# A change to a kernel

A Trainium2 kernel in Tile. Each change is traced through the code before it is run; then its result is given, and at the end why.

## The inputs

From the reference program:

~~~python
D_MODEL = 1024
BATCH = 1
SEQ = 512
DEPTH = 1
GRID_W = 64
CTX_LEN = 256
EPS = 1e-6
N_MOD = 6
SSD_EXPAND = 2
D_SSD = SSD_EXPAND * D_MODEL
SSD_HEADDIM = 64
SSD_HEADS = D_SSD // SSD_HEADDIM
SSD_GROUPS = 4
SSD_HPG = SSD_HEADS // SSD_GROUPS
SSD_STATE = 128
SSD_CONV = 3
SSD_CHUNK = 128
D_BC = SSD_GROUPS * SSD_STATE
D_XBC = D_SSD + 2 * D_BC
DT_MIN = 1e-3
DT_MAX = 1e-1
ATT_HEADS = 16
ATT_KV_HEADS = 4
ATT_GROUP = ATT_HEADS // ATT_KV_HEADS
ATT_HEADDIM = 64
WINDOW = 128
ATT_BLOCK = 128
D_Q = ATT_HEADS * ATT_HEADDIM
D_KV = ATT_KV_HEADS * ATT_HEADDIM
ROPE_BASE = 10000.0
D_FF = 2816
FFN_CONV = 3
N_BRANCH = 2
Z0 = 0
XBC0 = Z0 + D_SSD
DT0 = XBC0 + D_XBC
Q0 = DT0 + 2 * SSD_HEADS
K0 = Q0 + D_Q
V0 = K0 + D_KV
G0 = V0 + D_KV
D_IN = G0 + N_BRANCH * D_MODEL
kernel_name = 'hybrid_ssd_swa_convffn_dit_block'
_drawn_inputs = setup_inputs
def setup_inputs(seed: int = 0) -> dict:
    key = jax.random.key(seed)
    ks = jax.random.split(key, 24)
    f32 = jnp.float32
    def nrm(k, shape, scale):
        return jax.random.normal(k, shape, f32) * scale
    dt0 = jnp.exp(jax.random.uniform(ks[10], (DEPTH, 2, SSD_HEADS), f32,
                                     math.log(DT_MIN), math.log(DT_MAX)))
    return {
        'x': nrm(ks[0], (BATCH, SEQ, D_MODEL), 1.0),
        'c': nrm(ks[1], (BATCH, D_MODEL), 1.0),
        'ctx': nrm(ks[2], (BATCH, CTX_LEN, D_MODEL), 1.0),
        'c_ctx': nrm(ks[3], (D_MODEL,), 1.0),
        'w_mod': nrm(ks[4], (DEPTH, D_MODEL, N_MOD * D_MODEL), 0.5 * D_MODEL ** -0.5),
        'b_mod': nrm(ks[5], (DEPTH, N_MOD * D_MODEL), 0.01),
        'norm1_g': 1.0 + nrm(ks[6], (DEPTH, D_MODEL), 0.05),
        'norm2_g': 1.0 + nrm(ks[7], (DEPTH, D_MODEL), 0.05),
        'w_in': nrm(ks[8], (DEPTH, D_MODEL, D_IN), D_MODEL ** -0.5),
        'ssd_conv_w': nrm(ks[9], (DEPTH, SSD_CONV, D_XBC), SSD_CONV ** -0.5),
        'ssd_conv_b': nrm(ks[11], (DEPTH, D_XBC), 0.01),
        'ssd_dt_bias': dt0 + jnp.log(-jnp.expm1(-dt0)),
        'ssd_a_log': jnp.log(jax.random.uniform(ks[12], (DEPTH, 2, SSD_HEADS), f32, 1.0, 16.0)),
        'ssd_d': 1.0 + nrm(ks[13], (DEPTH, SSD_HEADS), 0.1),
        'ssd_norm_g': 1.0 + nrm(ks[14], (DEPTH, D_SSD), 0.05),
        'w_o_ssd': nrm(ks[15], (DEPTH, D_SSD, D_MODEL), D_SSD ** -0.5),
        'w_o_att': nrm(ks[16], (DEPTH, D_Q, D_MODEL), D_Q ** -0.5),
        'att_sink': nrm(ks[17], (DEPTH, ATT_HEADS), 0.5),
        'w_out': nrm(ks[18], (DEPTH, D_MODEL, D_MODEL), D_MODEL ** -0.5),
        'w_up': nrm(ks[19], (DEPTH, D_MODEL, 2 * D_FF), D_MODEL ** -0.5),
        'ffn_conv_w': nrm(ks[20], (DEPTH, FFN_CONV, 2 * D_FF), FFN_CONV ** -0.5),
        'ffn_conv_b': nrm(ks[21], (DEPTH, 2 * D_FF), 0.01),
        'w_down': nrm(ks[22], (DEPTH, D_FF, D_MODEL), D_FF ** -0.5),
        'final_g': 1.0 + nrm(ks[23], (D_MODEL,), 0.05),
    }
def setup_inputs(seed=0):
    import zlib
    import numpy as np
    out = dict(_drawn_inputs(seed))
    spreads = {}
    factors = {'ctx': 3.87,
     'b_mod': 5.243,
     'norm1_g': 4.355,
     'norm2_g': 3.575,
     'ssd_conv_b': 23.441,
     'ssd_d': 55.552,
     'ssd_norm_g': 6.632,
     'att_sink': 8.0,
     'ffn_conv_b': 8.0}
    for name, (base, spread) in spreads.items():
        noise = np.random.default_rng([zlib.crc32(name.encode()), seed]).standard_normal(out[name].shape)
        drawn = base * np.exp(spread * noise) if base else spread * noise
        out[name] = __import__('jax').numpy.asarray(drawn.astype(out[name].dtype))
    for name, factor in factors.items():
        out[name] = (out[name] * factor).astype(out[name].dtype)
    return out
~~~

## The kernel

This version passes the check below. Parts that the changes do not touch are left out, as marked.

~~~python
from contextlib import ExitStack
import numpy as np
import concourse.bass as bass
import concourse.tile as tile
from concourse import bacc, bass_utils, mybir
from concourse._compat import with_exitstack
F32 = mybir.dt.float32
F32R = mybir.dt.float32r
U8 = mybir.dt.uint8
AF = mybir.ActivationFunctionType
ALU = mybir.AluOpType
AX = mybir.AxisListType
PSUM = bass.MemoryType.PSUM
DRAM = bass.MemoryType.DRAM
P = 128
D = 1024
L = 512
LC = 256
KT = D // P
EPS = 1e-6
NFF = 22
NEG = -1e30
V_BMOD = 0
V_N1 = 48
V_N2 = 56
V_FG = 64
V_SG = 72
V_CW = 88
V_CB = 160
V_FW = 184
V_FB = 316
NV = 360
def raw(ap):
    return ap.bitcast(F32)
# ... lines 35 to 64 left out
):
    nc = tc.nc
    V, S, G, T = nc.vector, nc.scalar, nc.gpsimd, nc.tensor
    cpool = ctx.enter_context(tc.tile_pool(name="cpool", bufs=1))
    wpool = ctx.enter_context(tc.tile_pool(name="wpool", bufs=2))
    hpool = ctx.enter_context(tc.tile_pool(name="hpool", bufs=1))
    tpool = ctx.enter_context(tc.tile_pool(name="tpool", bufs=2))
    dpool = ctx.enter_context(tc.tile_pool(name="dpool", bufs=1, space=DRAM))
    banks_ = {}
    def psum_pools(**sizes):
        if banks_:
            banks_["s"].close()
        s = banks_["s"] = ExitStack()
        for name, (n, w) in sizes.items():
            pool = s.enter_context(tc.tile_pool(name="p" + name, bufs=n, space=PSUM, reuse_waits="tile"))
            banks_[name] = pool, w
    def bank(name):
        pool, w = banks_[name]
        return pool.tile([P, 512 * w], F32, tag=name, name=name)
    psum_pools(acc=(3, 1), mis=(5, 1))
    ctx.callback(lambda: banks_["s"].close())
    def dump(name, ap):
        if dbg is not None and name in dbg:
            nc.sync.dma_start(dbg[name], ap)
    def accb():
        return bank("acc")
    def misb():
        return bank("mis")
    TMP = {"ta": 3, "tb": 2, "tc": 2, "te": 2, "tm": 1}
    def tmp(tag):
        return tpool.tile([P, 512], F32, tag=tag, name=tag, bufs=TMP[tag])
# ... lines 96 to 110 left out
    for i in range(24):
        src["x", i] = wx[i], 1024
    for i in range(2 * NFF):
        src["up", i] = wup[i], 1024
    def load_raw(key):
        a, n = src[key]
        r = wpool.tile([P, 1024], F32, tag="raw", name="wraw", bufs=3)
        nc.sync.dma_start(r[:, :n], a)
        return r, n
    def split(r, n, hi, lo):
        S.copy(hi[:, :n], r[:, :n])
        V.tensor_tensor(lo[:, :n], r[:, :n], raw(hi[:, :n]), ALU.subtract)
    def load(key):
        r, n = load_raw(key)
        if key[0] == "m":
            return r
        hi = wpool.tile([P, 1024], F32R, tag="whi", name="whi", bufs=2)
        lo = wpool.tile([P, 1024], F32R, tag="wlo", name="wlo", bufs=2)
        split(r, n, hi, lo)
        return hi, lo
    def run(prog, ahead=1):
        seq = [k for keys, _ in prog for k in keys]
        have, nload, nuse = {}, 0, 0
        for keys, fn in prog:
            nuse += len(keys)
            while nload < min(nuse + ahead, len(seq)):
                have[seq[nload]] = load(seq[nload])
                nload += 1
            fn(*[have.pop(k) for k in keys])
    def weave(a, b):
        r, n, m = [], len(a), len(b)
        for i in range(n):
            r.append(a[i])
            r += b[i * m // n : (i + 1) * m // n]
        return r
    BETWEEN = []
    def gemm(targets, w, nk=KT, m=P, k0=0, first=True, last=True, ks=None):
        hi, lo = w
        for k in range(nk) if ks is None else ks:
            wh, wl = hi[:, k * m : (k + 1) * m], lo[:, k * m : (k + 1) * m]
            a, b = first and k == 0, last and k == nk - 1
            for ps, xh, xl in targets:
                T.matmul(ps, wh, xh[:, k0 + k, :], start=a, stop=False)
                T.matmul(ps, wh, xl[:, k0 + k, :], start=False, stop=False)
            for ps, xh, xl in targets:
                T.matmul(ps, wl, xh[:, k0 + k, :], start=False, stop=b)
            if BETWEEN and k % 3 == 1:
                BETWEEN.pop(0)()
    ident = cpool.tile([P, P], F32, name="ident")
    vec = cpool.tile([P, NV], F32, name="vec")
    ccs = cpool.tile([P, KT, 2], F32, name="ccs")
    bcs = cpool.tile([P, 48], F32, name="bcs")
    nsink = cpool.tile([P, 16], F32, name="nsink")
    dtv = cpool.tile([64, 2], F32, name="dtv")
    sel = cpool.tile([P, P], U8, name="sel")
    ones = cpool.tile([P, P], F32, name="ones")
    rmsc = cpool.tile([P, 2], F32, name="rmsc")
    phalf = cpool.tile([P, 4], F32, name="phalf")
    csil = cpool.tile([P, KT, 2], F32, name="csil")
    half = cpool.tile([P, NV - V_CW], F32, name="half")
    a1 = cpool.tile([P, KT, 2], F32, name="a1")
    s1 = cpool.tile([P, KT, 2], F32, name="s1")
    bp1 = cpool.tile([P, KT], F32, name="bp1")
    mod2 = cpool.tile([P, 32], F32, name="mod2")
    ta_d = dpool.tile([8, P, L], F32, name="ta_d")
    ts_d = dpool.tile([8, P, L], F32, name="ts_d")
    zs_d = dpool.tile([16, P, L], F32, name="zs_d")
    ao_d = dpool.tile([8, P, L], F32, name="ao_d")
    yz_d = dpool.tile([16, P, L], F32, name="yz_d")
    cs_d = dpool.tile([64, L], F32, name="cs_d")
    tt_d = dpool.tile([64, 4], F32, name="tt_d")
    def col(base, i):
        return vec[:, base + i : base + i + 1]
    def hcol(base, i):
        return half[:, base - V_CW + i : base - V_CW + i + 1]
    def rms_sums(ps, part, nblk, c, first, last):
        for i in range(nblk):
            T.matmul(
                ps[:, i : i + 1], part[:, i * P : (i + 1) * P], rmsc[:, c : c + 1],
                start=first and i == 0, stop=last, skip_group_check=True,
            )
    def rms_root(ps, nblk, eps):
        rs = cpool.tile([P, 4], F32, tag="rs", name="rs", bufs=2)
        ms = cpool.tile([P, 4], F32, tag="ms", name="ms", bufs=2)
        V.tensor_scalar_add(ms[:, :nblk], ps[:, :nblk], eps)
        G.tensor_tensor(rs[:, :nblk], ms[:, :nblk], phalf[:, :nblk], ALU.pow)
        return rs
    def rms_spread(rs, nblk, late=False):
        pb = misb()
        for i in range(nblk):
            m = T.transpose(pb[:, i * P : (i + 1) * P], rs[:, i : i + 1].to_broadcast([P, P]), ident)
            if i == 0 and late:
                tc.keep_in_program_order(m)
        return pb
    def rms_finish(ps, nblk, eps):
        return rms_spread(rms_root(ps, nblk, eps), nblk)
    def rms_sums_of(parts, nblk, c, eps):
        ps = misb()
        for n, part in enumerate(parts):
            rms_sums(ps, part, nblk, c, n == 0, n == len(parts) - 1)
        return rms_root(ps, nblk, eps)
    def rms_scale(parts, nblk, c, eps):
        return rms_spread(rms_sums_of(parts, nblk, c, eps), nblk)
    def in_sbuf(pb, nblk, name):
        full = hpool.tile([P, nblk * P], F32, tag="rbc%d" % nblk, name=name)
        S.copy(full, pb[:, : nblk * P])
        return full
    hlh = hpool.tile([P, KT, L], F32R, tag="hlh", name="hlh")
    hll = hpool.tile([P, KT, L], F32R, tag="hll", name="hll")
    hch = hpool.tile([P, KT, LC], F32R, tag="hch", name="hch")
    hcl = hpool.tile([P, KT, LC], F32R, tag="hcl", name="hcl")
    LAT = lambda ps: (ps[:, :L], hlh, hll)
    CTX = lambda ps: (ps[:, :LC], hch, hcl)
    ssq = hpool.tile([P, L], F32, name="ssq")
    apool = ExitStack()
    ap = apool.enter_context(tc.tile_pool(name="apool", bufs=1))
    cosb = ap.tile([P, L], F32, name="cosb")
    sinb = ap.tile([P, L], F32, name="sinb")
    winm = ap.tile([P, 896], F32, name="winm")
    banks_first = {}
    with tc.tile_pool(name="spool", bufs=1) as sp:
        xs_ = sp.tile([P, KT, L], F32, name="xsb")
        xc_ = sp.tile([P, KT, LC], F32, name="xcb")
        csil32 = sp.tile([P, KT, 32], F32, name="csil32")
        sel2 = sp.tile([P, 2], F32, name="sel2")
        def load_mod(i):
            t = sp.tile([P, 4, 256], F32, tag="wm", name="wm", bufs=5)
            nc.sync.dma_start(t, wm1[i].rearrange("p (k c) -> p k c", k=4))
            return t
        def load_w0(j):
            r = sp.tile([P, 640], F32, tag="w0", name="w0", bufs=3)
            nc.sync.dma_start(r, w0[j])
            return r
# ... lines 244 to 256 left out
        V.memset(ones, 1.0)
        S.activation(csil, ccs, AF.Tanh, scale=0.5)
        V.scalar_tensor_tensor(csil, csil, 1.0, ccs, ALU.add, ALU.mult)
        V.tensor_scalar_mul(csil, csil, 0.5)
# ... lines 261 to 263 left out
        V.tensor_scalar_add(bp1, vec[:, V_BMOD + 8 : V_BMOD + 16], 1.0)
        pmod, pkc, pq0 = accb(), accb(), accb()
        def mod(j):
            for u in range(2):
                i = 2 * j + u
                w = mod_raw.pop(i) if i in mod_raw else load_mod(i)
                for k in range(4):
                    z = slice(32 * k, 32 * k + 32)
                    T.matmul(pmod[z, 0:256], csil32[:, 4 * u + k, :], w[:, k, :], start=u == 0, stop=u == 1)
            row = tmp("tm")[:, :256]
            S.copy(row, pmod[:, 0:256])
            for i in range(2):
                T.matmul(pmod[:, 256 + 2 * i : 258 + 2 * i], row[:, i * P : (i + 1) * P], sel2, start=True, stop=True)
            V.tensor_scalar(s1[:, j, :], pmod[:, 256:258], col(V_BMOD, j), None, ALU.add)
            V.tensor_scalar(a1[:, j, :], pmod[:, 258:260], bp1[:, j : j + 1], col(V_N1, j), ALU.add, ALU.mult)
        def rms_in(x_, q, n, name):
            for k in range(KT):
                if k == 0:
                    S.activation(q, x_[:, k, :], AF.Square)
                else:
                    sq = tmp(("ta", "tb")[k % 2])[:, :n]
                    S.activation(sq, x_[:, k, :], AF.Square)
                    V.tensor_tensor(q, q, sq, ALU.add)
            return in_sbuf(rms_scale([q], n // P, 0, EPS), n // P, name)
        r_l = rms_in(xs_, ssq, L, "r_l")
        mod(0)
        r_c = rms_in(xc_, tmp("te")[:, :LC], LC, "r_c")
        pk = [misb(), misb()]
        pv = [misb(), misb(), misb()]
        W0 = {}
        def norm(j):
            hi = sp.tile([P, 640], F32R, tag="w0h", name="w0h", bufs=2)
            lo = sp.tile([P, 640], F32R, tag="w0l", name="w0l", bufs=2)
            for i, (x_, r_, hh, hl) in enumerate(((xs_, r_l, hlh, hll), (xc_, r_c, hch, hcl))):
                a, s = a1[:, j, i : i + 1], s1[:, j, i : i + 1]
                xr = x_[:, j, :]
                V.scalar_tensor_tensor(xr, xr, a, r_, ALU.mult, ALU.mult)
                S.activation(hh[:, j, :], xr, AF.Identity, bias=s)
                V.scalar_tensor_tensor(hl[:, j, :], xr, s, raw(hh[:, j, :]), ALU.add, ALU.subtract)
                if i == 0:
                    split(w0_raw.pop(j), 640, hi, lo)
            W0[j] = hi, lo
        def products(j):
            hi, lo = W0.pop(j)
            st, en = j == 0, j == KT - 1
            def stat(c, po, hh, hl, st, en, **kw):
                wh, wl = hi[:, c * P : (c + 1) * P], lo[:, c * P : (c + 1) * P]
                T.matmul(po, wh, hh[:, j, :], start=st, stop=False, **kw)
                T.matmul(po, wh, hl[:, j, :], start=False, stop=False, **kw)
                T.matmul(po, wl, hh[:, j, :], start=False, stop=en, **kw)
            def vals(t, hh, hl, c0):
                wh, wl = hi[:, 384:640], lo[:, 384:640]
                a, b = hh[:, j, c0 : c0 + P], hl[:, j, c0 : c0 + P]
                po = pv[t // 2][:, (t % 2) * 256 : (t % 2) * 256 + 256]
                T.matmul(po, a, wh, start=st and t % 2 == 0, stop=False, skip_group_check=True)
                T.matmul(po, a, wl, start=False, stop=False, skip_group_check=True)
                T.matmul(po, b, wh, start=False, stop=en, skip_group_check=True)
# ... lines 321 to 348 left out
    def z_step(i):
        def fn(w):
            ps = accb()
            gemm([LAT(ps)], w)
            t = tmp("tb")
            S.activation(t, ps, AF.Tanh, scale=0.5)
            o = tmp("te")
            V.scalar_tensor_tensor(o, t, 1.0, ps, ALU.add, ALU.mult)
            nc.sync.dma_start(zs_d[i], o)
        return [("z", i)], fn
    def g_step(i):
        def fn(w):
            ps = accb()
            gemm([LAT(ps)], w)
            t = tmp("tb")
            S.activation(t, ps, AF.Tanh, scale=0.5)
            nc.sync.dma_start((ts_d if i < 8 else ta_d)[i % 8], t)
        return [("g", i)], fn
# ... lines 367 to 369 left out
        def fn(r):
            if kk == 0:
                macc[0] = tmp("tm")
            acc = macc[0]
            for u in range(2):
                k = 2 * kk + u
                sc = csil[:, k, 0:1]
                if k == 0:
                    V.tensor_scalar_mul(acc, r[:, 0:512], sc)
                else:
                    V.scalar_tensor_tensor(acc, r[:, u * 512 : u * 512 + 512], sc, acc, ALU.mult, ALU.add)
            if kk == 3:
                ps = misb()
                for c in range(4):
                    T.matmul(ps[:, c : c + 1], acc[:, c * P : (c + 1) * P], ones[:, 0:1], start=True, stop=True)
                z = slice(4 * cg, 4 * cg + 4)
                V.tensor_tensor(mod2[:, z], ps[:, 0:4], vec[:, V_BMOD + 16 + 4 * cg : V_BMOD + 20 + 4 * cg], ALU.add)
        return [("m", i)], fn
    a2pool = ExitStack()
    a2p = a2pool.enter_context(tc.tile_pool(name="a2pool", bufs=1, reuse_waits="tile"))
    att_pool = ExitStack()
    att = att_pool.enter_context(tc.tile_pool(name="attpool", bufs=1, side="right")).tile([P, 8, L], F32, name="att")
    khi = a2p.tile([P, 4, 768], F32R, name="khi")
    klo = a2p.tile([P, 4, 768], F32R, name="klo")
    vst = a2p.tile([P, 6, 4, P], F32R, name="vst")
    def rope(ps, scale):
        sw = tmp("ta")
        for d, s in ((0, 32), (32, 0), (64, 96), (96, 64)):
            S.activation(sw[d : d + 32, :], ps[s : s + 32, :], AF.Copy, scale=scale)
        r = tmp("tb")
        V.scalar_tensor_tensor(r, ps, scale, cosb, ALU.mult, ALU.mult)
        V.tensor_tensor(sw, sw, sinb, ALU.mult)
        V.tensor_tensor(r, r, sw, ALU.add)
        return r
    def split_k(r, t, lo, hi):
        n = hi - lo
        for u in range(2):
            a, j = 64 * u, 2 * t + u
            for b in (0, 64):
                S.copy(khi[b : b + 64, j, lo:hi], r[a : a + 64, :n])
                V.tensor_tensor(klo[b : b + 64, j, lo:hi], r[a : a + 64, :n], raw(khi[b : b + 64, j, lo:hi]), ALU.subtract)
    def keys(t):
        split_k(rope(pk[t], -0.125), t, 0, L)
        rc = tmp("tc")
        S.activation(rc[:, :LC], pkc[:, t * LC : (t + 1) * LC], AF.Copy, scale=-0.125)
        split_k(rc, t, L, 768)
    Q = {}
    def q_split(ps, t):
        r = rope(ps, 1.0)
        for u in range(2):
            a, b = 64 * u, 64 - 64 * u
            q = a2p.tile([P, L], F32R, tag="q", name="q", bufs=7)
            S.copy(q[a : a + 64, :], r[a : a + 64, :])
            V.tensor_tensor(q[b : b + 64, :], r[a : a + 64, :], raw(q[a : a + 64, :]), ALU.subtract)
            Q[2 * t + u] = q
    def values(t):
        pv_ = pv[t // 2][:, (t % 2) * 256 : (t % 2) * 256 + 256].rearrange("p (h d) -> p h d", h=4)
        S.copy(vst[:, t, :, 0:64], pv_)
        V.tensor_tensor(vst[:, t, :, 64:128], pv_, raw(vst[:, t, :, 0:64]), ALU.subtract)
    def q_step(t):
        def fn(w):
            ps = accb()
            gemm([LAT(ps)], w)
            q_split(ps, t)
        return [("q", t)], fn
# ... lines 435 to 443 left out
    def block(j, b):
        k0, k1 = max(b - 1, 0) * P, min(b + 2, 4) * P
# ... lines 446 to 450 left out
        mneg = a2p.tile([P, 4], F32, tag="mneg", name="mneg", bufs=2)
        den = a2p.tile([P, 4], F32, tag="den", name="den", bufs=2)
        pts = []
        for i in range(4):
# ... lines 455 to 465 left out
            p = a2p.tile([P, 640], F32, tag="p", name="p", bufs=7)
# ... lines 467 to 473 left out
        es = a2p.tile([P, 4], F32, tag="es", name="es", bufs=2)
# ... lines 475 to 481 left out
        for c, t in enumerate(order):
# ... lines 483 to 485 left out
            pth = a2p.tile([P, L], F32R, tag="pth", name="pth", bufs=2)
            ptl = a2p.tile([P, L], F32R, tag="ptl", name="ptl", bufs=2)
# ... lines 488 to 499 left out
    F = {}
# ... lines 501 to 513 left out
    tabp = bpool.enter_context(tc.tile_pool(name="tabp", bufs=1, reuse_waits="tile"))
    TA = tabp.tile([P, 4, P], F32, name="TA")
    TB = tabp.tile([P, 4, P], F32, name="TB")
    TC = tabp.tile([P, 4, 64], F32, name="TC")
    eT = tabp.tile([P, 64, 4], F32, name="eT")
    epool = ExitStack()
    ep = epool.enter_context(tc.tile_pool(name="epool", bufs=1, reuse_waits="tile"))
    atth = ep.tile([P, 8, L], F32R, name="atth")
    attl = ep.tile([P, 8, L], F32R, name="attl")
    def dt_tables(w):
# ... lines 524 to 526 left out
        v = ep.tile(shp, F32, tag="d0", name="dv")
        e = ep.tile(shp, F32, tag="d1", name="de")
        u = ep.tile(shp, F32, tag="d2", name="du")
        u2 = ep.tile(shp, F32, tag="d3", name="du2")
        S.activation(v[:, :L], pl[:64, :L], AF.Identity, bias=dtv[:, 0:1])
        S.activation(v[:, L:], pc[:64, :LC], AF.Identity, bias=dtv[:, 0:1])
        nA = cpool.tile([64, 1], F32, name="nA")
# ... lines 534 to 536 left out
        S.activation(e, e, AF.Exp, scale=-1.0)
# ... lines 538 to 548 left out
        ln = ep.tile([64, L], F32, tag="d4", name="dln")
        V.tensor_scalar(ln, dt[:, :L], 2.0 ** -60, None, ALU.max)
        S.activation(ln, ln, AF.Ln)
        deep = ep.tile([64, L], U8, tag="d5", name="ddeep")
        V.tensor_scalar(deep, v[:, :L], -40.0, None, ALU.is_lt)
        V.copy_predicated(ln, deep, v[:, :L])
        la, cs = e, u
# ... lines 556 to 563 left out
        tt = cpool.tile([64, 6], F32, name="tt")
# ... lines 565 to 568 left out
        tb = cpool.tile([P, 256], F32, name="tb")
        nc.sync.dma_start(tb, tt_d.rearrange("a b -> (a b)").partition_broadcast(P))
        S.activation(eT.rearrange("p a b -> p (a b)"), tb, AF.Exp)
        sa = ep.tile([P, 768], F32, tag="d6", name="dsa")
        sb = ep.tile([P, L], F32, tag="d7", name="dsb")
# ... lines 574 to 587 left out
        ps = misb()
# ... lines 589 to 591 left out
        ps = misb()
# ... lines 593 to 595 left out
        ps = misb()
# ... lines 597 to 599 left out
    def att_split():
        for k in range(8):
            S.copy(atth[:, k, :], att[:, k, :])
            V.tensor_tensor(attl[:, k, :], att[:, k, :], raw(atth[:, k, :]), ALU.subtract)
    def oa_step(o):
        def fn(w):
            ps = accb()
            gemm([(ps, atth, attl)], w)
            t = tmp("te")
            S.copy(t, ps)
            nc.sync.dma_start(ao_d[o], t)
        return [("oa", o)], fn
# ... lines 612 to 615 left out
    bp = bpool.enter_context(tc.tile_pool(name="bpool", bufs=1, reuse_waits="tile"))
    def conv_half(ps, n, base_w, base_b, i, stride, o):
        S.activation(o[:, :n], ps[:, :n], AF.Identity, scale=hcol(base_w, stride + i), bias=hcol(base_b, i))
        V.scalar_tensor_tensor(o[:, 1:n], ps[:, 0 : n - 1], hcol(base_w, i), o[:, 1:n], ALU.mult, ALU.add)
        V.scalar_tensor_tensor(o[:, 0 : n - 1], ps[:, 1:n], hcol(base_w, 2 * stride + i), o[:, 0 : n - 1], ALU.mult, ALU.add)
    def conv_silu(ps, n, i, o):
        a = tmp("ta")
        conv_half(ps, n, V_CW, V_CB, i, 24, a)
        t = tmp("tb")
        S.activation(t[:, :n], a[:, :n], AF.Tanh)
        V.scalar_tensor_tensor(o[:, :n], t[:, :n], 1.0, a[:, :n], ALU.add, ALU.mult)
    def flat(a):
        return a.rearrange("p a b -> p (a b)")
    def h8(a):
        return a.rearrange("p (h d) -> p h d", h=8)
    def bc64(a):
        return a.unsqueeze(2).to_broadcast([P, 8, 64])
    GR = [{} for _ in range(4)]
    TURN = []
    def turn():
        for t, n, put in TURN:
            ps = misb()
            for c in range(n):
                T.transpose(ps[:, c * P : (c + 1) * P], t[:, c * P : (c + 1) * P], ident)
            put(ps)
        TURN.clear()
    def proj_steps(g):
        d = GR[g]
        def b_fn(w):
            d["xs"] = bp.tile([P, 4, 512], F32, tag="xs", name="xs", bufs=2)
            d["xsc"] = bp.tile([P, 2, 512], F32, tag="xsc", name="xsc", bufs=1)
            d["Bkc"] = bp.tile([P, 2, P], F32, tag="Bkc", name="Bkc", bufs=2)
            d["Bk"] = bp.tile([P, 4, P], F32, tag="Bk", name="Bk", bufs=2)
            d["BT"] = bp.tile([P, L], F32, tag="BT", name="BT", bufs=2)
# ... lines 650 to 658 left out
        def c_fn(w):
            d["CT"] = bp.tile([P, L], F32, tag="CT", name="CT", bufs=2)
            pl = accb()
            gemm([LAT(pl)], w)
            turn()
            conv_silu(pl, L, 20 + g, d["CT"])
# ... lines 665 to 686 left out
    def ssd_steps(g):
        d = GR[g]
        def weigh(x, c, w):
            xw = bp.tile([P, 512], F32, tag="xw", name="xw", bufs=2)
            V.tensor_tensor(h8(xw), h8(x[:, c, :]), bc64(w), ALU.mult)
            return xw
        def new_state(dr):
            return bp.tile([P, 512], F32, tag="st%d" % dr, name="st", bufs=4 if dr else 2)
        def weigh_in(dr, c):
            z0 = 32 * dr + 8 * g
            return weigh(d["xs"], c, TA[:, c, 64 + z0 : 72 + z0])
        def advance(s, dr, c, xw):
            z0 = 32 * dr + 8 * g
            ps = misb()
            T.matmul(ps, d["Bk"][:, c, :], xw, start=True, stop=True)
            n = new_state(dr)
            G.tensor_tensor(h8(n), h8(s), bc64(eT[:, z0 : z0 + 8, c]), ALU.mult)
            V.tensor_tensor(n, n, ps, ALU.add)
            return n
        def states():
            d["Sb"] = [None] * 4
            def weigh_ctx(dr):
                z = slice(32 * dr + 8 * g, 32 * dr + 8 * g + 8)
                d["xw"] = [weigh(d["xsc"], c, TC[:, c, z]) for c in range(2)]
            def sum_ctx(dr):
                ps = misb()
                for c in range(2):
                    T.matmul(ps, d["Bkc"][:, c, :], d["xw"][c], start=c == 0, stop=c == 1)
                n = new_state(dr)
                S.copy(n, ps)
                if dr:
                    d["Sb"][3] = n
                else:
                    d["Sf"] = n
            def first():
                turn()
                weigh_ctx(1)
            def second():
                sum_ctx(1)
                weigh_ctx(0)
            def third():
                sum_ctx(0)
                d["xw"] = weigh_in(1, 3)
            def back(c):
                d["Sb"][c - 1] = advance(d["Sb"][c], 1, c, d["xw"])
                if c > 1:
                    d["xw"] = weigh_in(1, c - 1)
            BETWEEN.extend([first, second, third] + [lambda c=c: back(c) for c in (3, 2, 1)])
            d["y"] = bp.tile([P, 4, 512], F32, tag="y", name="y", bufs=1)
        def chunk_in(c):
            fb = []
            for dr in range(2):
                f = bp.tile([P, 8, P], F32, tag="fb", name="fb", bufs=4)
# ... lines 740 to 742 left out
                nc.sync.dma_start(f, a)
                fb.append(f)
            cb = misb()
            tok = slice(c * P, (c + 1) * P)
            T.matmul(cb[:, :P], d["BT"][:, tok], d["CT"][:, tok], start=True, stop=True)
            cbd = bp.tile([P, 1], F32, tag="cbd", name="cbd", bufs=2)
            junk = bp.tile([P, P], F32, tag="junk", name="junk", bufs=1)
            V.tensor_tensor_reduce(
                junk, cb[:, :P], ident, op0=ALU.mult, op1=ALU.add, scale=1.0, scalar=0.0, accum_out=cbd
            )
            coef = bp.tile([P, 8], F32, tag="coef", name="coef", bufs=2)
            V.scalar_tensor_tensor(coef, TB[:, c, 96 + 8 * g : 104 + 8 * g], cbd, bcs[:, 8 * g : 8 * g + 8], ALU.mult, ALU.add)
            d["E"], d["coef"] = [], coef
            for q in range(2):
                E = bp.tile([P, 4, P], F32, tag="E", name="E", bufs=3)
                eb = misb()
                F4 = fb[0][:, 4 * q : 4 * q + 4, :]
                for u in range(4):
# ... lines 761 to 767 left out
                V.tensor_tensor(E, E, cb[:, :P].unsqueeze(1).to_broadcast([P, 4, P]), ALU.mult)
                d["E"].append(E)
        def chunk_out(c):
            xs, y, coef = d["xs"], d["y"], d["coef"]
            tok = slice(c * P, (c + 1) * P)
            parts = []
            for dr, s in ((0, d["Sf"]), (1, d["Sb"][c])):
                ps = misb()
                T.matmul(ps, d["CT"][:, tok], s, start=True, stop=True)
                z0 = 32 * dr + 8 * g
                t = tmp("te")
                V.tensor_tensor(h8(t), h8(ps), bc64(TB[:, c, z0 : z0 + 8]), ALU.mult)
                parts.append(t)
            yd = misb()
            for h in range(8):
                T.matmul(
                    yd[:, h * 64 : (h + 1) * 64], d["E"][h // 4][:, h % 4, :], xs[:, c, h * 64 : (h + 1) * 64],
                    start=True, stop=True,
                )
            dx = bp.tile([P, 512], F32, tag="tf", name="dx", bufs=1)
            G.tensor_tensor(h8(dx), h8(xs[:, c, :]), bc64(coef), ALU.mult)
            G.tensor_tensor(dx, dx, parts[1], ALU.add)
            G.tensor_tensor(dx, dx, parts[0], ALU.add)
            V.tensor_tensor(y[:, c, :], yd, dx, ALU.add)
            if c < 3:
                d["Sf"] = advance(d["Sf"], 0, c, weigh_in(0, c))
        def gate():
# ... lines 795 to 797 left out
            for ct in range(4):
                i = 4 * g + ct
                zt = bp.tile([P, L], F32, tag="zs", name="zs", bufs=2)
                nc.sync.dma_start(zt, zs_d[i])
                ps = misb()
                for c in range(4):
                    T.transpose(ps[:, c * P : (c + 1) * P], y[:, c, ct * P : (ct + 1) * P], ident)
                yz = bp.tile([P, 512], F32, tag="tg", name="yz", bufs=2)
                V.tensor_tensor(yz, ps, zt, ALU.mult)
                nc.sync.dma_start(yz_d[i], yz)
                if i == 0:
                    S.activation(ssq, yz, AF.Square)
                else:
                    sq = bp.tile([P, 512], F32, tag="th", name="sq", bufs=1)
                    S.activation(sq, yz, AF.Square)
                    G.tensor_tensor(ssq, ssq, sq, ALU.add)
        r = [([], states)]
        for c in range(4):
# ... lines 816 to 819 left out
    for g in range(4):
        s = ssd_steps(g)
        f = fill[n2 + g : n2 + 1 + g]
        b = proj_steps(g + 1) if g < 3 else fill[n2 + 4 : n3]
        m = msteps[2 * g : 2 * g + 2]
        prog += s[0:1] + f + b[0:1] + s[1:2] + m[0:1] + b[1:2]
        for c in range(4):
            prog += s[2 + 2 * c : 4 + 2 * c] if c < 3 else s[8:9]
            prog += b[2 + c : 3 + c]
            if c == 1:
# ... lines 830 to 834 left out
    cp = c1pool.enter_context(tc.tile_pool(name="c1pool", bufs=1, reuse_waits="tile"))
    ldt = [cp.tile([P, L], F32, name="ld%d" % i) for i in range(3)]
    yh, yl = [None] * 4, [None] * 4
    for i, n in ((0, "h"), (3, "h"), (0, "l"), (1, "h"), (1, "l"), (2, "h"), (2, "l"), (3, "l")):
        (yh if n == "h" else yl)[i] = cp.tile([P, 4, L], F32R, name="y%s%d" % (n, i))
    def y_split():
        for k in range(16):
            t = tmp("ta") if k < 4 else ldt[k % 3] if k % 6 < 3 else cp.tile([P, L], F32, tag="ld", name="ld", bufs=3)
            nc.sync.dma_start(t, yz_d[k])
            h, l = yh[k // 4][:, k % 4, :], yl[k // 4][:, k % 4, :]
            S.activation(h, t, AF.Copy, scale=col(V_SG, k))
            V.scalar_tensor_tensor(l, t, col(V_SG, k), raw(h), ALU.mult, ALU.subtract)
    mh = hpool.tile([P, 8, L], F32R, tag="hlh", name="mh")
    ml = hpool.tile([P, 8, L], F32R, tag="hll", name="ml")
    def os_step(o):
        def fn(w0, w1):
            ld = []
            for i, s in enumerate((ts_d, ta_d, ao_d)):
                t = ldt[i] if o % 2 else cp.tile([P, L], F32, tag="ld", name="ld", bufs=3)
                nc.sync.dma_start(t, s[o])
                ld.append(t)
            ts, ta, ao = ld
            if o > 1:
                gates(ts, ta, ao)
            ps = accb()
            for u in range(4):
                gemm([(ps, yh[u], yl[u])], (w0, w1)[u // 2], k0=-4 * (u % 2), first=u == 0, last=u == 3, ks=range(4 * (u % 2), 4 * (u % 2) + 4))
            if o == 0:
                rs = rms_sums_of([ssq], 4, 1, 4.0 * EPS)
                F["os"] = lambda: merge(ps, ts, ta, ao, o)
                F["rm"] = rs
                return
            if o == 1:
                F["rs"] = in_sbuf(rms_spread(F["rm"], 4, late=True), 4, "r_s")
                F["os"]()
            merge(ps, ts, ta, ao, o)
        def gates(ts, ta, ao):
            V.scalar_tensor_tensor(ao, ta, 1.0, ao, ALU.add, ALU.mult)
            V.scalar_tensor_tensor(ts, ts, 1.0, F["rs"], ALU.add, ALU.mult)
        def merge(ps, ts, ta, ao, o):
            if o < 2:
                gates(ts, ta, ao)
            u = tmp("tb")
            V.tensor_tensor(u, ps, ts, ALU.mult)
            V.tensor_tensor(u, u, ao, ALU.add)
            S.copy(mh[:, o, :], u)
            V.tensor_tensor(ml[:, o, :], u, raw(mh[:, o, :]), ALU.subtract)
            if o == 0:
                dump("merged", u)
        return [("os", 2 * o), ("os", 2 * o + 1)], fn
    x1 = [hpool.tile([P, 4, L], F32, tag=t, name="x1") for t in ("hch", "hcl")]
    q2 = hpool.tile([P, L], F32, name="q2")
    g1h = cpool.tile([P, 8], F32, name="g1h")
    a2 = cpool.tile([P, 8], F32, name="a2")
    def vectors():
        V.scalar_tensor_tensor(a2, mod2[:, 16:24], 1.0, vec[:, V_N2 : V_N2 + 8], ALU.add, ALU.mult)
    HL = L // 2
    HALF = [slice(0, HL), slice(HL, L)]
    def add_square(q, x, o):
        if o == 0:
            S.activation(q, x, AF.Square)
        else:
            sq = tmp("tc")
            S.activation(sq, x, AF.Square)
            V.tensor_tensor(q, q, sq, ALU.add)
    def half_gemm(ps, xh, xl, z, ws, split):
        n, nk = 0, sum(split)
        for (wh, wl), m in zip(ws, split):
            for k in range(m):
                c = slice(k * P, (k + 1) * P)
                h, l = xh[:, n, z], xl[:, n, z]
                T.matmul(ps[:, :HL], wh[:, c], h, start=n == 0, stop=False)
                T.matmul(ps[:, :HL], wh[:, c], l, start=False, stop=False)
                T.matmul(ps[:, :HL], wl[:, c], h, start=False, stop=n == nk - 1)
                n += 1
    def half_sums(pf, q, u):
        rms_sums(pf[:, 2 * u : 2 * u + 2], q[:, HALF[u]], 2, 0, u == 0, False)
    def half_norm(pf, parts, u):
        for n, x in enumerate(parts):
            sq = tmp("tc")[:, :HL]
            S.activation(sq, x, AF.Square)
            rms_sums(pf[:, 2 * u : 2 * u + 2], sq, 2, 0, False, n == len(parts) - 1)
        return rms_finish(pf[:, 2 * u : 2 * u + 2], 2, EPS)
    def out_step(o):
        def fn(w):
            xt = tmp("te")
            nc.sync.dma_start(xt, xT[o // 2, :, (o % 2) * L : (o % 2 + 1) * L])
            ps = accb()
            gemm([(ps, mh, ml)], w)
            if o == 0:
                V.tensor_scalar_mul(g1h, mod2[:, 0:8], 0.5)
            xo = x1[o // 4][:, o % 4, :]
            V.scalar_tensor_tensor(xo, ps, g1h[:, o : o + 1], xt, ALU.mult, ALU.add)
            add_square(q2, xo, o)
        return [("out", o)], fn
    def out_last(w6, w7):
        xt = [tmp("te") for _ in range(2)]
        for i in range(2):
            nc.sync.dma_start(xt[i], xT[3, :, i * L : (i + 1) * L])
        F["pf"] = misb()
        F["r2"] = []
        for u, z in enumerate(HALF):
            for i, w in enumerate((w6, w7)):
                ps = accb()
                half_gemm(ps, mh, ml, z, [w], [8])
                if i == 0:
                    half_sums(F["pf"], q2, u)
                V.scalar_tensor_tensor(x1[1][:, 2 + i, z], ps[:, :HL], g1h[:, 6 + i : 7 + i], xt[i][:, z], ALU.mult, ALU.add)
            F["r2"].append(half_norm(F["pf"], [x1[1][:, 2 + i, z] for i in range(2)], u))
    h2h = hpool.tile([P, KT, L], F32R, tag="hlh", name="h2h")
    h2l = hpool.tile([P, KT, L], F32R, tag="hll", name="h2l")
    def norm2_k(k, u):
        a, s, z = a2[:, k : k + 1], mod2[:, 8 + k : 9 + k], HALF[u]
        xr = tmp("tb")[:, :HL]
        V.scalar_tensor_tensor(xr, x1[k // 4][:, k % 4, z], a, F["r2"][u][:, :HL], ALU.mult, ALU.mult)
        S.activation(h2h[:, k, z], xr, AF.Identity, bias=s)
        V.scalar_tensor_tensor(h2l[:, k, z], xr, s, raw(h2h[:, k, z]), ALU.add, ALU.subtract)
    def close_c1():
        c1pool.close()
        c2pool = ctx.enter_context(tc.tile_pool(name="c2pool", bufs=1, reuse_waits="tile"))
        F["h"] = c2pool.tile([P, NFF, L], F32R, name="fh")
        F["l"] = c2pool.tile([P, NFF, L], F32R, name="fl")
    def up_first(pa, pb, t):
        a = tmp("ta")
        conv_half(pa, L, V_FW, V_FB, t, 44, a)
        th = tmp("tb")
        S.activation(th, a, AF.Tanh)
        V.scalar_tensor_tensor(a, th, 1.0, a, ALU.add, ALU.mult)
        return a
    def up_second(a, pb, t):
        b = tmp("tc")
        i = NFF + t
        S.activation(b, pb, AF.Identity, scale=col(V_FW, 44 + i), bias=col(V_FB, i))
        V.scalar_tensor_tensor(b[:, 1:], pb[:, :-1], col(V_FW, i), b[:, 1:], ALU.mult, ALU.add)
        V.scalar_tensor_tensor(b[:, :-1], pb[:, 1:], col(V_FW, 88 + i), b[:, :-1], ALU.mult, ALU.add)
        V.tensor_tensor(a, a, b, ALU.mult)
        S.copy(F["h"][:, t, :], a)
        V.tensor_tensor(F["l"][:, t, :], a, raw(F["h"][:, t, :]), ALU.subtract)
    def up_step(t):
        def fn(wa, wb):
            pa, pb = accb(), accb()
            if t == 0:
                for u, z in enumerate(HALF):
                    for k in range(KT):
                        norm2_k(k, u)
                        for ps, (wh, wl) in ((pa, wa), (pb, wb)):
                            c, st, en = slice(k * P, (k + 1) * P), u == 0 and k == 0, k == KT - 1
                            kw = dict(skip_group_check=True)
                            T.matmul(ps[:, z], wh[:, c], h2h[:, k, z], start=st, stop=False, **kw)
                            T.matmul(ps[:, z], wh[:, c], h2l[:, k, z], start=False, stop=False, **kw)
                            T.matmul(ps[:, z], wl[:, c], h2h[:, k, z], start=False, stop=en, **kw)
                a = up_first(pa, pb, t)
            else:
                gemm([(pa, h2h, h2l)], wa)
                a = up_first(pa, pb, t)
                gemm([(pb, h2h, h2l)], wb)
            up_second(a, pb, t)
        return [("up", t), ("up", NFF + t)], fn
    q3 = hpool.tile([P, L], F32, tag="q2", name="q3")
    def down_step(o):
        def fn(*w):
            ps = accb()
            for i, n in ((0, 8), (1, 8), (2, 6)):
                gemm([(ps, F["h"], F["l"])], w[i], nk=n, k0=8 * i, first=i == 0, last=i == 2)
            xo = x1[o // 4][:, o % 4, :]
            V.scalar_tensor_tensor(xo, ps, mod2[:, 24 + o : 25 + o], xo, ALU.mult, ALU.add)
            add_square(q3, xo, o)
        return [("dn", 3 * o + i) for i in range(3)], fn
    def down_last(*w):
        pf = misb()
        for u in range(2):
            half_sums(pf, q3, u)
        scaled = {}
        for i, c in enumerate((5, 6)):
            scaled[c] = tmp("te")[:, :HL]
            S.activation(scaled[c], x1[1][:, c % 4, HALF[1]], AF.Copy, scale=col(V_FG, c))
        for u, z in enumerate(HALF):
            ps = accb()
            half_gemm(ps, F["h"], F["l"], z, w, [8, 8, 6])
            xo = x1[1][:, 3, z]
            V.scalar_tensor_tensor(xo, ps[:, :HL], mod2[:, 31:32], xo, ALU.mult, ALU.add)
            r3 = half_norm(pf, [xo], u)
            if u:
                r3s = tmp("tc")[:, :HL]
                S.copy(r3s, r3[:, :HL])
            for cs in ((0, 1), (2, 3), (4,), (5, 6), (7,)):
                t = tmp("ta").rearrange("p (a b) -> p a b", a=2)
                for v, c in enumerate(cs):
                    if u and c in scaled:
                        G.tensor_tensor(t[:, v, :], scaled[c], r3s, ALU.mult)
                    else:
                        V.scalar_tensor_tensor(
                            t[:, v, :], x1[c // 4][:, c % 4, z], col(V_FG, c), r3[:, :HL], ALU.mult, ALU.mult
                        )
                n = len(cs)
                nc.sync.dma_start(out[cs[0] * P : (cs[0] + n) * P, z].rearrange("(a p) t -> p a t", a=n), t[:, :n, :])
    run(
        [([], y_split)]
        + fill[n3:]
        + [os_step(o) for o in range(2)]
        + weave([os_step(o) for o in range(2, 8)], msteps[8:18])
        + weave([out_step(o) for o in range(6)], msteps[18:24])
        + [([], vectors)]
        + [([("out", 6), ("out", 7)], out_last), ([], close_c1)]
        + weave([up_step(t) for t in range(NFF)], msteps[24:])
        + [down_step(o) for o in range(7)]
        + [([("dn", 21 + i) for i in range(3)], down_last)]
    )
def _cols(w, cols):
    n = len(cols) // P
    k = w.shape[0] // P
    return np.ascontiguousarray(w[:, cols].reshape(k, P, n, P).transpose(2, 1, 0, 3).reshape(n, P, k * P))
def _per_channel(v):
    return v.reshape(-1, P).T
# ... lines 1049 to 1051 left out
):
# ... lines 1053 to 1057 left out
    q0 = dt0 + 64
    k0, v0, g0 = q0 + 1024, q0 + 1280, q0 + 1536
    half = np.r_[0:16, 32:48, 16:32, 48:64]
    perm = lambda base, heads: np.concatenate([base + 64 * h + half for h in range(heads)])
    A = np.arange
    d = {}
    d["xT"] = ca(x[0].T.reshape(4, 2, P, L).transpose(0, 2, 1, 3).reshape(4, P, 2 * L))
    d["ctxT"] = ca(ctx[0].T.reshape(2, 4, P, LC).transpose(0, 2, 1, 3).reshape(2, P, 4 * LC))
    d["cc"] = ca(np.stack([c[0], c_ctx], 1).reshape(KT, P, 2).transpose(1, 0, 2))
    cw, fw = f(ssd_conv_w)[0], f(ffn_conv_w)[0]
    d["vecs"] = ca(
# ... lines 1069 to 1078 left out
    d["bc"] = ca(np.concatenate([f(ssd_d)[0], f(att_sink)[0]]))
    d["wm1"] = ca(w_mod[:, :2048].reshape(2, 4, P, 2, KT, P).transpose(4, 0, 2, 1, 3, 5).reshape(16, P, 1024))
    d["wm2"] = ca(w_mod[:, 2048:].reshape(4, 2, P, 8, 512).transpose(3, 0, 2, 1, 4).reshape(8, 4, P, 1024))
    d["wq"] = _cols(w_in, perm(q0, 16))
    d["w0"] = ca(w_in[:, np.r_[perm(k0, 4), perm(q0, 2), v0:g0]].reshape(KT, P, 640))
    d["wdt"] = ca(w_in[:, dt0:q0].reshape(KT, P, 64).transpose(1, 0, 2).reshape(P, 512))
    d["wx"] = _cols(w_in, A(xbc0, dt0))
    d["wz"] = _cols(w_in, A(z0, xbc0))
# ... lines 1087 to 1089 left out
    d["wout"] = _cols(w_out, A(1024))
    d["wup"] = _cols(w_up, A(2 * NFF * P))
    d["wdn"] = _cols(w_down, A(1024))
    d["ident_d"] = np.eye(P, dtype=np.float32)
# ... lines 1094 to 1097 left out
    d["cos_d"] = ca(np.tile(cos, (4, 1)))
    d["sin_d"] = ca(np.tile(np.concatenate([-sin, sin]), (2, 1)))
# ... lines 1100 to 1105 left out
def kernel(**inputs):
    arrays = pack(**inputs)
    nc = bacc.Bacc("TRN2", target_bir_lowering=False, num_devices=1)
    aps = {k: nc.dram_tensor(k, a.shape, mybir.dt.from_np(a.dtype), kind="ExternalInput").ap() for k, a in arrays.items()}
    out = nc.dram_tensor("out", (D, L), F32, kind="ExternalOutput").ap()
    with tile.TileContext(nc) as tc:
        tile_hybrid_layer(tc, out=out, **aps)
    nc.finalize()
    res = bass_utils.run_bass_kernel_spmd(nc, [arrays], core_ids=[0])
    return np.ascontiguousarray(res.results[0]["out"].T)[None]
~~~

## The check

Each version is built for the chip and then run in the instruction-level simulator with its race detector on. The run must end, and the outputs must be finite and agree with the reference within bounds. A version can fail by a data race, a semaphore race, a deadlock, NaN or inf, wrong values, a read of memory that it has not written, or a refusal by the build. The simulator fills memory that was never written with NaN and refuses most reads of bytes that still belong to an earlier tile. Tile gives a tile its slot at its first write; tiles of one tag take their slots in the order in which the code first writes them, while other ready work may be reordered; a deadlock over slots is found when the kernel is built. The race detector takes semaphore waits and drains, with what follows from them, as order. Queue order serves between TensorE's matmuls and transposes, except in the row-tile case below; on another engine it does not order a compute instruction's write after an earlier compute instruction's read, whatever the distance. It also counts as data races, when nothing orders them, two engines on one PSUM bank and 32-partition quadrant, reads included; two matmuls from different row tiles of one tiling mode into one bank and quadrant; and two Pool instructions in which different Q7 cores both read or both write the same 16 partitions, the cores being counted from each operand's start partition. A wait on an engine's compute instruction covers its earlier compute instructions. Most reads of SBUF or PSUM bytes last written under another tensor's name are refused, padding included.

## Change 1, to the kernel above

~~~diff
--- before.py
+++ after.py
@@ -120,10 +120,15 @@
     def split(r, n, hi, lo):
         S.copy(hi[:, :n], r[:, :n])
         V.tensor_tensor(lo[:, :n], r[:, :n], raw(hi[:, :n]), ALU.subtract)
+    ELSEWHERE = {}
     def load(key):
         r, n = load_raw(key)
         if key[0] == "m":
             return r
+        if key in ELSEWHERE:
+            hi, lo = ELSEWHERE[key]()
+            split(r, n, hi, lo)
+            return hi, lo
         hi = wpool.tile([P, 1024], F32R, tag="whi", name="whi", bufs=2)
         lo = wpool.tile([P, 1024], F32R, tag="wlo", name="wlo", bufs=2)
         split(r, n, hi, lo)
@@ -897,24 +902,32 @@
             sq = tmp("tc")
             S.activation(sq, x, AF.Square)
             V.tensor_tensor(q, q, sq, ALU.add)
-    def half_gemm(ps, xh, xl, z, ws, split):
-        n, nk = 0, sum(split)
-        for (wh, wl), m in zip(ws, split):
-            for k in range(m):
-                c = slice(k * P, (k + 1) * P)
-                h, l = xh[:, n, z], xl[:, n, z]
-                T.matmul(ps[:, :HL], wh[:, c], h, start=n == 0, stop=False)
-                T.matmul(ps[:, :HL], wh[:, c], l, start=False, stop=False)
-                T.matmul(ps[:, :HL], wl[:, c], h, start=False, stop=n == nk - 1)
-                n += 1
+    def half_gemm(ps, xh, xl, z, w, m, k0, nk, after={}):
+        wh, wl = w
+        for k in range(m):
+            n, c = k0 + k, slice(k * P, (k + 1) * P)
+            h, l = xh[:, n, z], xl[:, n, z]
+            T.matmul(ps[:, :HL], wh[:, c], h, start=n == 0, stop=False)
+            T.matmul(ps[:, :HL], wh[:, c], l, start=False, stop=False)
+            T.matmul(ps[:, :HL], wl[:, c], h, start=False, stop=n == nk - 1)
+            if n in after:
+                after[n]()
     def half_sums(pf, q, u):
         rms_sums(pf[:, 2 * u : 2 * u + 2], q[:, HALF[u]], 2, 0, u == 0, False)
-    def half_norm(pf, parts, u):
-        for n, x in enumerate(parts):
-            sq = tmp("tc")[:, :HL]
-            S.activation(sq, x, AF.Square)
-            rms_sums(pf[:, 2 * u : 2 * u + 2], sq, 2, 0, False, n == len(parts) - 1)
-        return rms_finish(pf[:, 2 * u : 2 * u + 2], 2, EPS)
+    def half_squares(parts):
+        r = []
+        for x in parts:
+            r.append(tmp("tc")[:, :HL])
+            S.activation(r[-1], x, AF.Square)
+        return r
+    def half_root(pf, sqs, u):
+        for n, sq in enumerate(sqs):
+            rms_sums(pf[:, 2 * u : 2 * u + 2], sq, 2, 0, False, n == len(sqs) - 1)
+        return rms_root(pf[:, 2 * u : 2 * u + 2], 2, EPS)
+    def last_piece():
+        t = cp.tile([P, 2, 1024], F32R, tag="yh0", name="wlast")
+        return t[:, 0, :], t[:, 1, :]
+    ELSEWHERE["out", 7] = last_piece
     def out_step(o):
         def fn(w):
             xt = tmp("te")
@@ -931,18 +944,24 @@
         xt = [tmp("te") for _ in range(2)]
         for i in range(2):
             nc.sync.dma_start(xt[i], xT[3, :, i * L : (i + 1) * L])
-        F["pf"] = misb()
+        pf = F["pf"] = misb()
         F["r2"] = []
-        for u, z in enumerate(HALF):
-            for i, w in enumerate((w6, w7)):
-                ps = accb()
-                half_gemm(ps, mh, ml, z, [w], [8])
-                if i == 0:
-                    half_sums(F["pf"], q2, u)
-                V.scalar_tensor_tensor(x1[1][:, 2 + i, z], ps[:, :HL], g1h[:, 6 + i : 7 + i], xt[i][:, z], ALU.mult, ALU.add)
-            F["r2"].append(half_norm(F["pf"], [x1[1][:, 2 + i, z] for i in range(2)], u))
-    h2h = hpool.tile([P, KT, L], F32R, tag="hlh", name="h2h")
-    h2l = hpool.tile([P, KT, L], F32R, tag="hll", name="h2l")
+        def root():
+            F["rs2"] = half_root(pf, F["sq2"], 0)
+        def spread():
+            F["r2"].append(rms_spread(F["rs2"], 2))
+        with tc.manual_schedule(engines={mybir.EngineType.PE}):
+            for u, z in enumerate(HALF):
+                for i, w in enumerate((w6, w7)):
+                    ps = accb()
+                    half_gemm(ps, mh, ml, z, w, 8, 0, 8, {} if u == 0 else {1: spread} if i else {5: root})
+                    if i == 0:
+                        half_sums(pf, q2, u)
+                    V.scalar_tensor_tensor(
+                        x1[1][:, 2 + i, z], ps[:, :HL], g1h[:, 6 + i : 7 + i], xt[i][:, z], ALU.mult, ALU.add
+                    )
+                F["sq2"] = half_squares([x1[1][:, 2 + i, z] for i in range(2)])
+    h2h, h2l = mh, ml
     def norm2_k(k, u):
         a, s, z = a2[:, k : k + 1], mod2[:, 8 + k : 9 + k], HALF[u]
         xr = tmp("tb")[:, :HL]
@@ -974,15 +993,20 @@
         def fn(wa, wb):
             pa, pb = accb(), accb()
             if t == 0:
-                for u, z in enumerate(HALF):
-                    for k in range(KT):
-                        norm2_k(k, u)
-                        for ps, (wh, wl) in ((pa, wa), (pb, wb)):
-                            c, st, en = slice(k * P, (k + 1) * P), u == 0 and k == 0, k == KT - 1
-                            kw = dict(skip_group_check=True)
-                            T.matmul(ps[:, z], wh[:, c], h2h[:, k, z], start=st, stop=False, **kw)
-                            T.matmul(ps[:, z], wh[:, c], h2l[:, k, z], start=False, stop=False, **kw)
-                            T.matmul(ps[:, z], wl[:, c], h2h[:, k, z], start=False, stop=en, **kw)
+                with tc.manual_schedule(engines={mybir.EngineType.PE}):
+                    for u, z in enumerate(HALF):
+                        for k in range(KT):
+                            norm2_k(k, u)
+                            if u == 0 and k == 3:
+                                F["rs2"] = half_root(F["pf"], F["sq2"], 1)
+                            if u == 0 and k == 5:
+                                F["r2"].append(rms_spread(F["rs2"], 2))
+                            for ps, (wh, wl) in ((pa, wa), (pb, wb)):
+                                c, st, en = slice(k * P, (k + 1) * P), u == 0 and k == 0, k == KT - 1
+                                kw = dict(skip_group_check=True)
+                                T.matmul(ps[:, z], wh[:, c], h2h[:, k, z], start=st, stop=False, **kw)
+                                T.matmul(ps[:, z], wh[:, c], h2l[:, k, z], start=False, stop=False, **kw)
+                                T.matmul(ps[:, z], wl[:, c], h2h[:, k, z], start=False, stop=en, **kw)
                 a = up_first(pa, pb, t)
             else:
                 gemm([(pa, h2h, h2l)], wa)
@@ -1004,16 +1028,9 @@
         pf = misb()
         for u in range(2):
             half_sums(pf, q3, u)
-        scaled = {}
-        for i, c in enumerate((5, 6)):
-            scaled[c] = tmp("te")[:, :HL]
-            S.activation(scaled[c], x1[1][:, c % 4, HALF[1]], AF.Copy, scale=col(V_FG, c))
-        for u, z in enumerate(HALF):
-            ps = accb()
-            half_gemm(ps, F["h"], F["l"], z, w, [8, 8, 6])
-            xo = x1[1][:, 3, z]
-            V.scalar_tensor_tensor(xo, ps[:, :HL], mod2[:, 31:32], xo, ALU.mult, ALU.add)
-            r3 = half_norm(pf, [xo], u)
+        scaled, r = {}, {}
+        def finish(u, r3):
+            z = HALF[u]
             if u:
                 r3s = tmp("tc")[:, :HL]
                 S.copy(r3s, r3[:, :HL])
@@ -1028,6 +1045,31 @@
                         )
                 n = len(cs)
                 nc.sync.dma_start(out[cs[0] * P : (cs[0] + n) * P, z].rearrange("(a p) t -> p a t", a=n), t[:, :n, :])
+                if cs[0] == 2:
+                    yield
+        def root():
+            r["s"] = half_root(pf, r["sq"], 0)
+        def spread():
+            r["f"] = finish(0, rms_spread(r["s"], 2))
+            next(r["f"])
+        def add(u):
+            xo = x1[1][:, 3, HALF[u]]
+            V.scalar_tensor_tensor(xo, ps[u][:, :HL], mod2[:, 31:32], xo, ALU.mult, ALU.add)
+            r["sq"] = half_squares([xo])
+        for i, c in enumerate((5, 6)):
+            scaled[c] = tmp("te")[:, :HL]
+            S.activation(scaled[c], x1[1][:, c % 4, HALF[1]], AF.Copy, scale=col(V_FG, c))
+        ps = [accb(), accb()]
+        with tc.manual_schedule(engines={mybir.EngineType.PE}):
+            for u, i in ((0, 0), (1, 0), (0, 1), (0, 2), (1, 1), (1, 2)):
+                half_gemm(ps[u], F["h"], F["l"], HALF[u], w[i], (8, 8, 6)[i], 8 * i, NFF, {11: root, 18: spread} if u else {})
+                if i == 2:
+                    add(u)
+            for _ in r["f"]:
+                pass
+            r["s"] = half_root(pf, r["sq"], 1)
+            for _ in finish(1, rms_spread(r["s"], 2)):
+                pass
     run(
         [([], y_split)]
         + fill[n3:]
~~~

### Trace

1. Hunks in order.
 - `load`: key `("out", 7)` takes its hi/lo pair from `ELSEWHERE`.
 - `half_gemm`: one weight piece per call, hooks after block `n`.
 - `half_norm` becomes `half_squares` (tag `tc`) and `half_root` (PSUM `pf`, tags `ms`, `rs`).
 - `last_piece`: tile `[P, 2, 1024]` F32R in `cp`, tag `yh0`.
 - `out_last`: PE in manual order, root and spread as hooks; `h2h, h2l = mh, ml`.
 - `up_step(0)`: PE manual, second root at k=3, second spread at k=5.
 - `down_last`: interleaved halves, two `acc` banks, generator `finish`.

2. When does `("out", 7)` load, and is `cp` open then? At the m-step after `out_step(5)`, `nuse + 1` reaches `out 6` only. `vectors` has no keys. At `out_last`, `nuse` grows by 2, so `out 7` and `up 0` load before `fn`. `cp` is assigned earlier in the same function and `close_c1` comes after `out_last`. It is open.

3. Does tag `yh0` name the old tile's slot? The old tile is made with `name="yh0"` and no tag. `q2` likewise is created by name alone, and `q3` takes `tag="q2"` to share with it. The three `ldt` tiles in one `bufs=1` pool are live together only if names separate them. The size is 4·512·4 = 8192 bytes before and 2·1024·4 = 8192 after. No growth follows. The last readers of `yh[0]` are the `os_step(7)` matmuls, in code before the load, so the slot release is reachable.

4. Are the new operands legal and written first? `t[:, 0, :]` and `t[:, 1, :]` are `[P, 1024]` access patterns. `split` writes both over `:n` with n=1024, S the first and V the second. `half_gemm` reads `wh[:, c]` for k=0..7, columns 0..1023. All bytes are written under the name `wlast`.

5. Slots of `whi`/`wlo` (2 each). `out 6` and `up 0` hold them in `out_last`. At `up_step(0)` the pieces `up 22` and `up 1` load. `up 22` takes `out 6`'s slot, whose last read is u=1, i=0. `up 1` needs `up 0`'s release, which comes from this step's own matmuls. Could that block? Only S and V writes of `up 1` wait, and no PE instruction in the step reads it. S and V are outside the manual engine set, so ready norm work can go ahead. No cycle.

6. `out_last` by hand.
 - u=0, i=0: 24 matmuls, then `half_sums(pf, q2, 0)`, whose i=0 has start=True and clears the bank's bits; column 1 overwrites.
 - u=0, i=1: second bank; then two `tc` squares.
 - u=1, i=0: hook `{5: root}`. `half_root` adds the two squares into columns 0:2 and V reads them. Then `half_sums(pf, q2, 1)` goes to columns 2:4 with start=False; the bits are still clear, so it overwrites.
 - u=1, i=1: hook `{1: spread}` transposes `rs2`; the fourth `acc` tile reuses the first, released by the first V add.
 The hooks use `F["sq2"]` of u=0, since u=1's list is assigned after both products.

7. Does V's read of `pf[:, 0:2]` meet PE's writes of `pf[:, 2:4]` in one bank? Both are within one tile `pf`, and Tile serialises same-bank pairs of two engines within a tensor. The Trainium skill's PSUM page requires a guard by bank × quadrant; this is it.

8. Could manual PE order wait on itself? Root's matmuls need S squares, which need V adds of u=0, fed by PE work earlier in the order. Spread needs Pool's `pow`, which needs V's add, which needs root's matmuls at n=5 of the prior piece. Every source precedes. The u=1 squares reuse the two `tc` slots after root's reads, also earlier.

9. `h2h, h2l = mh, ml`: in-place overwrite. `norm2_k(k, 0)` writes `mh[:, k, 0:256]` on S and `ml[:, k, 0:256]` on V. PE readers of those bytes are the `out_step` gemms and u=0 of `out_last`, all earlier in code, so each is a tracked write after read. u=1 of `out_last` reads columns 256:512, which `norm2_k(k, 1)` overwrites only later in code. If tracking were coarser, norm would merely wait for all of `out_last`, which PE has before it. The product at block k reads what `norm2_k(k, u)` just wrote. Nobody needs the merged values afterwards: `up_step` uses `h2h`, and the residual uses `x1`. Closed.

10. `up_step(0)`: u=0, k=0..2 products; k=3: `norm2_k(3, 0)`, then `half_root(F["pf"], F["sq2"], 1)` with u=1's squares; k=5: spread appends `r2[1]`. `norm2_k` for u=1 first reads `r2[1]` at k=0 of the second half, after it. `r2[0]` was appended in `out_last`. Start at u=0, k=0 clears each bank once; the second half's columns overwrite at its k=0, then add. `mis` holds `pf` and two spreads, under 5; `weave` puts no m-step before it.

11. New pool over the closed one: `F["h"]` may lie on `wlast`'s bytes. Its first write is in `up_second(0)`, after V's reads of `pa`/`pb`, whose matmuls follow `wlast`'s readers on PE. V waits for those matmuls, which the check counts as covering earlier PE work; `S.copy` to `F["h"]` waits on V. Ordered.

12. `down_last` slots: three pieces, two `whi`. `dn 23` needs `dn 21`'s slot. Calls run (0,0), (1,0): `w[0]` is finished in both halves. Then (0,1), (0,2) reads `w[2]`, whose load waits only on (1,0), then (1,1), (1,2). Had (0,2) stood before (1,0), manual order would lock; here it does not.

13. Hooks: u=1 covers n=0..7, 8..15, 16..21. Root at 11 falls in (1,1), after `add(0)` following (0,2), so `r["sq"]` exists. Spread at 18 falls in (1,2). `next` emits (0,1), (2,3) and stops at the yield; the later loop emits (4), (5,6), (7). Channel 7 reads `x1[1][:, 3, 0:256]`, added by `add(0)`. Each half starts at n=0 and stops at n=21 in its own bank.

14. `tc` in `down_last`: sq(0), sq(1), then `r3s` takes sq(0)'s slot, freed by root. `te`: two `scaled` tiles, the old `xt` being dead. `ta`: 3 slots, each freed by its output DMA. `pf` groups: sums 0 and 1, then squares 0 and 1, with one start. `finish(1)` reads `x1[1][:, 3, 256:512]` after `add(1)`.

15. Bodies of `m_step` and `products` are partly left out; their interfaces are unchanged.

16. No fault was found. The riskiest new access is the in-place norm into `mh`/`ml`, closed by `HALF[u]` separating the halves and by tracked write-after-read. The riskiest ordering is `dn 23`'s slot, closed by (1,0) preceding (0,2). The remaining doubt is how manual PE order acts in the builder. The forecast is a pass.

Verdict before the run: it passes the check (chance of passing: 84 in 100).

### Result

The version passed the check.

## Why change 1 passed

A near version deadlocked:

~~~text
DeadlockException: Deadlock detected!
Tile whi_11169 (needed by I-11171, InstTensorCopy from kernel.py::121) is waiting for a slot of tag 'whi' (without tag= or offset=, a tile's tag is its name) of pool 'wpool' (bufs=2); all of that tag's slots are held by whi_11086, whi_11163.
If the tiles on a line above must be live at the same time, raise bufs= for their tag or give some of them another tag.
  line 1138, in kernel: with tile.TileContext(nc) as tc:
~~~

From that version to this one (the hunks that bear on the fault; 4 others are left out):

~~~diff
--- before.py
+++ after.py
@@ -898,16 +903,14 @@
             S.activation(sq, x, AF.Square)
             V.tensor_tensor(q, q, sq, ALU.add)
-    def half_gemm(ps, xh, xl, z, ws, split, after={}):
-        n, nk = 0, sum(split)
-        for (wh, wl), m in zip(ws, split):
-            for k in range(m):
-                c = slice(k * P, (k + 1) * P)
-                h, l = xh[:, n, z], xl[:, n, z]
-                T.matmul(ps[:, :HL], wh[:, c], h, start=n == 0, stop=False)
-                T.matmul(ps[:, :HL], wh[:, c], l, start=False, stop=False)
-                T.matmul(ps[:, :HL], wl[:, c], h, start=False, stop=n == nk - 1)
-                if n in after:
-                    after[n]()
-                n += 1
+    def half_gemm(ps, xh, xl, z, w, m, k0, nk, after={}):
+        wh, wl = w
+        for k in range(m):
+            n, c = k0 + k, slice(k * P, (k + 1) * P)
+            h, l = xh[:, n, z], xl[:, n, z]
+            T.matmul(ps[:, :HL], wh[:, c], h, start=n == 0, stop=False)
+            T.matmul(ps[:, :HL], wh[:, c], l, start=False, stop=False)
+            T.matmul(ps[:, :HL], wl[:, c], h, start=False, stop=n == nk - 1)
+            if n in after:
+                after[n]()
     def half_sums(pf, q, u):
         rms_sums(pf[:, 2 * u : 2 * u + 2], q[:, HALF[u]], 2, 0, u == 0, False)
@@ -1040,20 +1046,29 @@
                 n = len(cs)
                 nc.sync.dma_start(out[cs[0] * P : (cs[0] + n) * P, z].rearrange("(a p) t -> p a t", a=n), t[:, :n, :])
+                if cs[0] == 2:
+                    yield
         def root():
             r["s"] = half_root(pf, r["sq"], 0)
         def spread():
-            finish(0, rms_spread(r["s"], 2))
+            r["f"] = finish(0, rms_spread(r["s"], 2))
+            next(r["f"])
+        def add(u):
+            xo = x1[1][:, 3, HALF[u]]
+            V.scalar_tensor_tensor(xo, ps[u][:, :HL], mod2[:, 31:32], xo, ALU.mult, ALU.add)
+            r["sq"] = half_squares([xo])
         for i, c in enumerate((5, 6)):
             scaled[c] = tmp("te")[:, :HL]
             S.activation(scaled[c], x1[1][:, c % 4, HALF[1]], AF.Copy, scale=col(V_FG, c))
+        ps = [accb(), accb()]
         with tc.manual_schedule(engines={mybir.EngineType.PE}):
-            for u, z in enumerate(HALF):
-                ps = accb()
-                half_gemm(ps, F["h"], F["l"], z, w, [8, 8, 6], {5: root, 11: spread} if u else {})
-                xo = x1[1][:, 3, z]
-                V.scalar_tensor_tensor(xo, ps[:, :HL], mod2[:, 31:32], xo, ALU.mult, ALU.add)
-                r["sq"] = half_squares([xo])
+            for u, i in ((0, 0), (1, 0), (0, 1), (0, 2), (1, 1), (1, 2)):
+                half_gemm(ps[u], F["h"], F["l"], HALF[u], w[i], (8, 8, 6)[i], 8 * i, NFF, {11: root, 18: spread} if u else {})
+                if i == 2:
+                    add(u)
+            for _ in r["f"]:
+                pass
             r["s"] = half_root(pf, r["sq"], 1)
-            finish(1, rms_spread(r["s"], 2))
+            for _ in finish(1, rms_spread(r["s"], 2)):
+                pass
     run(
         [([], y_split)]
~~~

Three pieces go into `down_last`, but `whi` has `bufs=2`. `dn 21` and `dn 22` fill the slots, so `dn 23` must wait for the last read of `dn 21`. With PE under `manual_schedule`, that read must come before the first read of `dn 23`. The order `(0, 0), (1, 0), (0, 1), (0, 2)` ensures it: both halves finish `w[0]` before `(0, 2)` reads `w[2]`.

The near version ran one `half_gemm` with `[8, 8, 6]` per half. Half 0 needed `w[2]` before half 1 had read `w[0]`, so the order closed a cycle.

The message names tiles, not keys, but the numbers fit `down_last` if each printed tile and instruction takes one id. `whi_11086` is followed by `wlo`, two split instructions, the `ps` tile, 66 matmuls, the V add, the `sq` tile with its two instructions, `wraw` and its load; the next id is 11163. Six more give 11169, and its copy is I-11171, as printed. So 11086, 11163 and 11169 are very likely `dn 21`, `dn 22` and `dn 23`.

The kernel before the change had the same per-half order, but PE was not under manual order there, so half 1's `w[0]` products could go ahead. The deciding rule, a slot freed only after its last reader, comes from the code with the message; no program was built, so nothing reached a chip.

The trace in hindsight. The forecast was right. Step 12 decided it: it placed `(1, 0)` before `(0, 2)` and said the other order "would lock", which is the near version's order and its message. Step 5's account of `whi` in `out_last` and `up_step` recounts correctly, as do the 8192 bytes of step 3 and hooks 11 and 18 of step 13. The pass settles step 16's doubt about manual PE order for this build. Step 3's reading of tag `yh0` rests on the message, which says that a tile without `tag=` has its name as its tag; the pass alone does not show that the slot was shared. Step 15 alone touched left-out lines and carried no weight.

To carry over. When an engine is put under manual order, list the pieces that share a tag in the order that engine reads them, and check that the last read of the piece whose slot is reused comes before the first read of the piece that waits for it.
